# A change to a kernel

A Trainium2 kernel in raw Bass. Each change is traced through the code before it is run; then its result is given, and at the end why.

## The inputs

From the reference program:

~~~python
D_MODEL = 1024
BATCH = 1
SEQ = 512
DEPTH = 1
N_META = 16
EPS = 1e-6
NEG = -1e30
M_HEADS = 8
M_DQK = 64
M_DV = 128
M_CHUNK = 64
A_HEADS = 8
A_NOPE = 128
A_ROPE = 64
A_DV = 128
Q_LORA = 256
KV_LORA = 128
ROPE_THETA = 10000.0
Q_BLOCK = 128
N_EXPERTS = 32
TOP_K = 4
D_FF = 1024
SWIGLU_ALPHA = 1.702
SWIGLU_LIMIT = 7.0
MOE_BLOCK = 128
IN_SIZES = (M_HEADS * M_DQK, M_HEADS * M_DQK, M_HEADS * M_DV, M_HEADS * M_DV,
            2 * M_HEADS, 2 * M_HEADS, Q_LORA, KV_LORA, A_ROPE, 2 * D_MODEL)
D_IN = sum(IN_SIZES)
IN_OFFSETS = tuple(int(s) for s in np.cumsum(IN_SIZES)[:-1])
kernel_name = 'hybrid_mlstm_mla_moe_encoder'
_drawn_inputs = setup_inputs
def setup_inputs(seed: int = 0) -> dict:
    key = jax.random.key(seed)
    ks = jax.random.split(key, 22)
    f32 = jnp.float32
    def nrm(k, shape, scale):
        return jax.random.normal(k, shape, f32) * scale
    def gain(k, shape):
        return 1.0 + 0.02 * jax.random.normal(k, shape, f32)
    f_bias = jnp.linspace(3.0, 6.0, M_HEADS, dtype=f32)[None, None, :]
    return {
        'x': nrm(ks[0], (BATCH, SEQ, D_MODEL), 1.0),
        'meta_tokens': nrm(ks[1], (N_META, D_MODEL), 1.0),
        'norm_mix': gain(ks[2], (DEPTH, D_MODEL)),
        'w_in': nrm(ks[3], (DEPTH, D_MODEL, D_IN), D_MODEL ** -0.5),
        'm_b_i': nrm(ks[4], (DEPTH, 2, M_HEADS), 0.1),
        'm_b_f': f_bias + nrm(ks[5], (DEPTH, 2, M_HEADS), 0.1),
        'm_norm': gain(ks[6], (DEPTH, M_HEADS, M_DV)),
        'w_m_proj': nrm(ks[7], (DEPTH, M_HEADS * M_DV, D_MODEL), (M_HEADS * M_DV) ** -0.5),
        'a_w_uq': nrm(ks[8], (DEPTH, Q_LORA, A_HEADS, A_NOPE + A_ROPE), Q_LORA ** -0.5),
        'a_w_ukv': nrm(ks[9], (DEPTH, KV_LORA, A_HEADS, A_NOPE + A_DV), KV_LORA ** -0.5),
        'a_norm_q': gain(ks[10], (DEPTH, Q_LORA)),
        'a_norm_kv': gain(ks[11], (DEPTH, KV_LORA)),
        'w_a_proj': nrm(ks[12], (DEPTH, A_HEADS * A_DV, D_MODEL), (A_HEADS * A_DV) ** -0.5),
        'w_out': nrm(ks[13], (DEPTH, D_MODEL, D_MODEL), D_MODEL ** -0.5),
        'norm_ffn': gain(ks[14], (DEPTH, D_MODEL)),
        'w_router': nrm(ks[15], (DEPTH, D_MODEL, N_EXPERTS), D_MODEL ** -0.5),
        'b_router': nrm(ks[16], (DEPTH, N_EXPERTS), 0.01),
        'w1': nrm(ks[17], (DEPTH, N_EXPERTS, D_MODEL, 2 * D_FF), D_MODEL ** -0.5),
        'b1': nrm(ks[18], (DEPTH, N_EXPERTS, 2 * D_FF), 0.01),
        'w2': nrm(ks[19], (DEPTH, N_EXPERTS, D_FF, D_MODEL), D_FF ** -0.5),
        'b2': nrm(ks[20], (DEPTH, N_EXPERTS, D_MODEL), 0.01),
        'norm_final': gain(ks[21], (D_MODEL,)),
    }
def setup_inputs(seed=0):
    import zlib
    import numpy as np
    out = dict(_drawn_inputs(seed))
    spreads = {}
    factors = {'m_b_i': 22.425,
     'a_norm_q': 5.521,
     'a_norm_kv': 4.253,
     'b1': 21.918,
     'b2': 25.136,
     'norm_final': 7.527,
     'm_norm': 6.429,
     'norm_ffn': 2.782,
     'b_router': 3.472}
    for name, (base, spread) in spreads.items():
        noise = np.random.default_rng([zlib.crc32(name.encode()), seed]).standard_normal(out[name].shape)
        drawn = base * np.exp(spread * noise) if base else spread * noise
        out[name] = __import__('jax').numpy.asarray(drawn.astype(out[name].dtype))
    for name, factor in factors.items():
        out[name] = (out[name] * factor).astype(out[name].dtype)
    return out
~~~

## The kernel

This version passes the check below. Parts that the changes do not touch are left out, as marked.

~~~python
import numpy as np
from contextlib import ExitStack
import concourse.bass as bass
from concourse import mybir
F32 = mybir.dt.float32
BF16 = mybir.dt.bfloat16
I32 = mybir.dt.int32
ALU = mybir.AluOpType
ACT = mybir.ActivationFunctionType
AX = mybir.AxisListType
P = 128
D = 1024
KT = D // P
T = 512
META = 16
MT = T // P
TK = T + META
H = 8
PAIRS = H // 2
DQK, DV = 64, 128
NOPE, ROPE, ADV = 128, 64, 128
QL, KVL = 256, 128
E = 32
TOPK = 4
FF = 1024
BANK = 512
SLOT = 2048
SLOTS = 12
NEG = -1e30
EPS = 1e-6
C_Q, C_K, C_V, C_O = 0, 512, 1024, 2048
C_IF, C_CQ, C_CKV, C_KR, C_G = 3072, 3104, 3360, 3488, 3552
C_MISC = C_G - C_IF
CAP = 96
TT = CAP // 32
QR = D // 4
NQ = 18
MAXOVER = T * TOPK // (CAP + 1)
OVW = 24
SPARE = CAP
ROUND = 12582912.0
AT_H, AT_END = MT + 1, 2 * MT + 1
ACT_ML, DVE_ML, DVE_AT, DVE_MX = 24, 41, 21, 2
K_ID, K_ONE, K_MF, K_MB, K_US, K_IO, K_EPS, K_HALF, K_QTR, K_END = 0, 128, 256, 384, 512, 640, 672, 673, 674, 676
def constant_tables():
# ... lines 46 to 60 left out
    cos, sin = np.cos(ang).astype(np.float32), np.sin(ang).astype(np.float32)
    rope = np.stack([np.tile(cos, (4, 1)), np.concatenate([-sin, sin, -sin, sin])], 1)
    pair = np.zeros((P, MT, TOPK, 2), np.float32)
    pair[:, :, :, 0] = (np.arange(P)[:, None] + P * np.arange(MT)[None, :])[:, :, None]
    spare = np.zeros((32, NQ, E, 2), np.float32)
    spare[:, :, :, 0] = T + np.arange(32)[:, None, None] + 32 * (np.arange(NQ) % TT)[None, :, None]
    return {"c_table": c, "c_rope": np.ascontiguousarray(rope), "c_pair": pair.reshape(P, -1),
            "c_spare": spare.reshape(32, -1)}
class Steps:
    def __init__(self, eng, sem, start=0, per=None):
        self.eng, self.sem, self.start, self.per, self.n = eng, sem, start, per, 0
    def did(self, ins):
        ins.then_inc(self.sem, 1)
        self.n += 1
    def settle(self):
        self.eng.wait_ge(self.sem, self.start + self.n)
    def alone(self, ins):
        self.did(ins)
        self.settle()
    def end(self):
        assert self.per is None or self.per == self.n, (self.per, self.n)
        return self.n
def program(nc, x, meta, norm_mix, w_in, m_b_i, m_b_f, m_norm, w_m_proj, w_uq, w_ukv, a_norm_q,
            a_norm_kv, w_a_proj, w_out, norm_ffn, w_router, b_router, w1, b1, w2, b2, norm_final,
            c_table, c_rope, c_pair, c_spare, out):
    with ExitStack() as ctx:
        build(ctx, nc, x, meta, norm_mix, w_in, m_b_i, m_b_f, m_norm, w_m_proj, w_uq, w_ukv,
              a_norm_q, a_norm_kv, w_a_proj, w_out, norm_ffn, w_router, b_router, w1, b1, w2, b2,
              norm_final, c_table, c_rope, c_pair, c_spare, out)
def build(ctx, nc, x, meta, norm_mix, w_in, m_b_i, m_b_f, m_norm, w_m_proj, w_uq, w_ukv, a_norm_q,
          a_norm_kv, w_a_proj, w_out, norm_ffn, w_router, b_router, w1, b1, w2, b2, norm_final,
          c_table, c_rope, c_pair, c_spare, out):
    def sb(name, cols, dt=F32, rows=P):
        return ctx.enter_context(nc.sbuf_tensor(name, [rows, cols], dt))
    def sem(name):
        return ctx.enter_context(nc.semaphore(name))
    def dram(name, shape, dt):
        return nc.dram_tensor(name, shape, dt, kind="Internal").ap()
    def view(t, at, *dims):
        n = 1
        for d in dims:
            n *= d
        v = t[:, at:at + n]
        if len(dims) == 2:
            v = v.rearrange("p (a b) -> p a b", a=dims[0])
        elif len(dims) == 3:
            v = v.rearrange("p (a b c) -> p a b c", a=dims[0], b=dims[1])
        return v
    ct = sb("ct", K_END)
    ident, ones = ct[:, K_ID:K_ID + P], ct[:, K_ONE:K_ONE + P]
    mask_f, mask_b = ct[:, K_MF:K_MF + P], ct[:, K_MB:K_MB + P]
    before = ct[:, K_US:K_US + P]
# ... lines 113 to 115 left out
    xs = view(x_sb, 0, MT, D)
    ring = sb("ring", SLOTS * SLOT)
# ... lines 118 to 121 left out
    at_sb = sb("at_sb", H * T)
# ... lines 123 to 131 left out
    def col(*dims):
        n = 1
        for d in dims:
            n *= d
        at_small[0] += n
        assert at_small[0] <= 1800, at_small
        return view(small, at_small[0] - n, *dims)
# ... lines 139 to 152 left out
    PS = ctx.enter_context(nc.psum_tensor("PS", [P, 8, BANK], F32))
# ... lines 154 to 156 left out
    x_tile_in = [sem(f"x_tile_in{m}") for m in range(MT + 1)]
# ... lines 158 to 179 left out
    wo_in, pe_h, h_out = map(sem, ("wo_in", "pe_h", "h_out"))
    w_r_sb = sb("w_r_sb", KT * E)
    b1_sb = sb("b1_sb", 4 * QR)
    b1_bc = [view(b1_sb, n * 2 * QR, 2, QR) for n in range(2)]
    ints = sb("ints", 192, I32)
    drow_i, over_i = ints[:, 0:16], ints[:, 16:16 + 2 * OVW + 1]
    drow_by = drow_i.rearrange("p (m k) -> p m k", m=MT)
    idx4 = view(ints, 68, TT, E)
    idx_g, idx_s = [ints[:, 164 + 3 * n:167 + 3 * n] for n in range(2)], [ints[:, 170 + 3 * n:173 + 3 * n] for n in range(2)]
    idx_ov = ints[:, 176:179]
    tabs = sb("tabs", 2 * TT * E + 2 * TT + 2 * MT * TOPK)
    tab = view(tabs, 0, TT, E, 2)
    tab_ov = view(tabs, 2 * TT * E, TT, 2)
    pair = tabs[:, 2 * TT * E + 2 * TT:].rearrange("p (m k v) -> p m k v", m=MT, k=TOPK)
    b_r, top8, n_gt, cnt, n_over, cum_over = col(E), col(MT, 8), col(MT), col(E), col(E), col(E)
    ov_e, ov_b, drow_f = col(OVW), col(OVW), col(MT, TOPK)
    gT = view(uT_sb, 0, T)
    zeros = view(at_sb, 2 * D, D)
    waits_passed = sem("waits_passed")
    zeros_ready, spare_zeroed = sem("zeros_ready"), sem("spare_zeroed")
    gains_in, wr_in, xt_ready, xt_stored, pe_xt, xtT_ready, pe_lg = map(sem, (
        "gains_in", "wr_in", "xt_ready", "xt_stored", "pe_xt", "xtT_ready", "pe_lg"))
    ex_in, ex_ready, sel_ready, pe_pos, rows_ready, table_ready, spare_in, placed, tab_in, idx4_ready = map(sem, (
        "ex_in", "ex_ready", "sel_ready", "pe_pos", "rows_ready", "table_ready", "spare_in", "placed", "tab_in", "idx4_ready"))
    g_all_ready, pe_gT, gT_ready, pe_b2, b2_added, acc_in = map(sem, ("g_all_ready", "pe_gT", "gT_ready", "pe_b2", "b2_added", "acc_in"))
    chunk_in = [sem(f"chunk_in{c}") for c in range(SLOTS)]
    xg_in, y_out, b1_in = [[sem(f"{name}{n}") for n in range(2)] for name in ("xg_in", "y_out", "b1_in")]
    idx_ready, pe_tx, xgT_ready, w1_used, w2_used, pe_hid, hid_used = map(sem, (
        "idx_ready", "pe_tx", "xgT_ready", "w1_used", "w2_used", "pe_hid", "hid_used"))
    g_ready, s_ready, act_ready, pe_ta, actT_ready, pe_y, y_ready = map(sem, (
        "g_ready", "s_ready", "act_ready", "pe_ta", "actT_ready", "pe_y", "y_ready"))
    tabo_in, idx_ov_ready = sem("tabo_in"), sem("idx_ov_ready")
    expert_steps = sem("expert_steps")
    out_ready, out_stored = sem("out_ready"), sem("out_stored")
    def slot(n):
        return n * SLOT
    w_misc = view(ring, slot(0), KT, C_MISC)
# ... lines 217 to 230 left out
    DEC = 9 * T
    def dec_f(hh, j):
        return view(ring, slot(3) + hh * DEC + j * T, T)
    def dec_b(hh, j):
        return view(ring, slot(3) + hh * DEC + (5 + j) * T, T)
    def diagonal(hh, d):
        at = slot(3) + hh * DEC + d * 5 * T
        return view(ring, at, MT, T + P)[:, :, 0:P]
# ... lines 239 to 254 left out
    sg = view(ring, slot(11), 2, T)
    mix_tmp = view(ring, slot(11) + 2 * T, T)
    w_o = view(ring, slot(4), KT, D)
    xt_dram = dram("xt_dram", [(T + SPARE) * 4, QR], F32)
    acc_dram = dram("acc_dram", [(T + SPARE) * 4, QR], F32)
    tab_dram = dram("tab_dram", [32 * NQ * E, 2], F32)
    xt_rows = xt_dram.rearrange("(t c) n -> t (c n)", c=4)
    acc_rows = acc_dram.rearrange("(t c) n -> t (c n)", c=4)
    tab_by = tab_dram.rearrange("(p q e) v -> p q e v", p=32, q=NQ)
    win = w_in.rearrange("(k p) n -> p k n", p=P)
    wuq = w_uq.rearrange("(k p) h n -> p k h n", p=P)
# ... lines 266 to 278 left out
    xg = [view(mix_sb, n * TT * QR, TT, QR) for n in range(2)]
# ... lines 280 to 282 left out
    y_sb = [view(hm_sb, (1 + n) * TT * QR, TT, QR) for n in range(2)]
# ... lines 284 to 286 left out
    CHUNK_SLOT = [0, 1, 2, 3, 8, 9, 10, 11, 4, 5, 6, 7]
# ... lines 288 to 291 left out
    def bank(b):
        return PS[:, b, :]
    def group(pe, out, pairs):
        for n, (w, r) in enumerate(pairs):
            last = nc.tensor.matmul(out, w, r, start=n == 0, stop=n == len(pairs) - 1)
        return last
    def passed(eng):
        eng.sem_inc(waits_passed, 1)
    def overflow(eng):
        eng.wait_ge(table_ready, 1)
        return eng.value_load(over_i[0:1, 2 * OVW:2 * OVW + 1], min_val=0, max_val=MAXOVER)
    block = ctx.enter_context(nc.Block())
    @block.sync
    def _(sp):
# ... lines 306 to 312 left out
        def load_ml(i, again):
            if again:
                sp.wait_ge(pe_k, i)
            sp.dma_start(wq_s, win[:, :, bass.ds(i * P + C_Q, P)]).then_inc(ml_w[0], 16)
            sp.dma_start(wk_s, win[:, :, bass.ds(i * P + C_K, P)]).then_inc(ml_w[0], 16)
            if again:
                sp.wait_ge(pe_v, i)
            sp.dma_start(wv_s, win[:, :, bass.ds(i * (2 * DV) + C_V, 2 * DV)]).then_inc(ml_w[1], 16)
            if again:
                sp.wait_ge(pe_o, i * 2)
            sp.dma_start(wo_s, win[:, :, bass.ds(i * (2 * DV) + C_O, 2 * DV)]).then_inc(ml_w[2], 16)
# ... lines 324 to 327 left out
        def load_at(i, again):
            if again:
                sp.wait_ge(pe_av2, i)
            for k in range(2):
                for c, w0, w in ((0, 0, NOPE), (2 * NOPE, NOPE, ROPE)):
                    sp.dma_start(w_q[:, k, c:c + 2 * w].rearrange("p (h n) -> p h n", h=2),
                                 wuq[:, k, bass.ds(i * 2, 2), w0:w0 + w]).then_inc(at_w, 16)
            sp.dma_start(w_kv, wukv[:, bass.ds(i * (2 * (NOPE + ADV)), 2 * (NOPE + ADV))]).then_inc(at_w, 16)
# ... lines 336 to 348 left out
        def load_w1(k, e):
            sp.dma_start(w1_c[k].rearrange("p c n -> p (c n)"),
                         w1v[:, bass.ds(e, 1), k, :].rearrange("p e n -> p (e n)")).then_inc(chunk_in[k], 16)
        def load_w2(c, e):
            sp.dma_start(w2_c[c], w2v[:, bass.ds(e, 1), 2 * c:2 * c + 2, :].rearrange("p e k n -> p (e k) n")).then_inc(chunk_in[8 + c], 16)
        def load_b1(n, e):
            for j in range(4):
                sp.dma_start(b1_bc[n][32 * j:32 * j + 32], b1_cols[bass.ds(e, 1), :, j, :].rearrange("e c n -> (e c) n").partition_broadcast(32)).then_inc(b1_in[n], 16)
        def load_up(i, n, e):
            for k in range(KT):
                if k < KT - 1:
                    sp.wait_ge(w1_used, i * (KT - 1) + (k + 2 - KT))
                else:
                    sp.wait_ge(pe_hid, i)
                load_w1(k, e)
                if k == 0:
                    load_b1(n, e)
        def load_down(i, e):
            for c in range(4):
                if c < 3:
                    sp.wait_ge(w2_used, i * 3 + (c - 2))
                else:
                    sp.wait_ge(pe_y, i)
                load_w2(c, e)
        for k in range(KT):
            load_w1(k, 0)
        load_b1(0, 0)
        sp.wait_ge(pe_h, 2 * MT)
        for c in range(4):
            load_w2(c, 0)
# ... lines 379 to 385 left out
        with sp.If(over > 0):
            with sp.Fori(0, over) as n:
                sp.wait_ge(y_out[0], n * 48 + 24 * E)
                expert = sp.value_load(over_i[0:1, bass.ds(n, 1)], min_val=0, max_val=E - 1)
                first = sp.value_load(over_i[0:1, bass.ds(n + OVW, 1)], min_val=0, max_val=NQ - TT)
                for j in range(4):
                    sp.dma_start(tab_ov[32 * j:32 * j + 32], tab_by[:, bass.ds(first, TT), bass.ds(expert, 1), :].rearrange("p q e v -> p q (e v)")).then_inc(tabo_in, 16)
                load_up(n + E, 0, expert)
                load_down(n + E, expert)
        sp.wait_ge(y_out[0], over * 48 + 24 * E)
        sp.wait_ge(y_out[1], 24 * E)
        for m in range(MT):
            sp.dma_start(xs[:, m, :], acc_rows[m * P:(m + 1) * P, :]).then_inc(x_tile_in[m], 16)
        for m in range(MT):
            sp.wait_ge(out_ready, m + 1)
            sp.dma_start(out[m * P:(m + 1) * P, :], xt[:, m, :]).then_inc(out_stored, 16)
        sp.wait_ge(out_stored, 16 * MT)
    @block.gpsimd
    def _(pool):
        st = Steps(pool, pool_steps)
# ... lines 406 to 416 left out
        for m in range(MT + 1):
            r = P if m < MT else META
            pool.wait_ge(sumsq_x, m + 1)
            st.alone(nc.gpsimd.tensor_scalar(rstd[0:r, m:m + 1], ss[0:r, m:m + 1], 1.0 / D, EPS, ALU.mult, ALU.add))
            nc.gpsimd.tensor_tensor(rstd[0:r, m:m + 1], rstd[0:r, m:m + 1], half_col[0:r, :], ALU.pow).then_inc(rstd_ready, 1)
        pool.wait_ge(misc_in, 16)
        for n in range(4):
# ... lines 424 to 428 left out
            st.did(nc.gpsimd.tensor_copy(w_kr[:, 1, :, ROPE * n + hr:ROPE * (n + 1)], w_misc[:, :, kr0:kr0 + hr]))
        st.settle()
        pool.sem_inc(pad_ready, 1)
        nc.gpsimd.memset(zeros, 0.0).then_inc(zeros_ready, 1)
        pool.wait_ge(zeros_ready, 1)
        for rows in (xt_rows, acc_rows):
            pool.dma_start(rows[T:T + SPARE, :], zeros[0:SPARE, :]).then_inc(spare_zeroed, 16)
        base = st.end()
        pool.wait_ge(m_stored, 16)
        nc.gpsimd.memset(v_sb[:, :, :, DV:DV + 1], 1.0).then_inc(ones_ready, 1)
        with pool.Fori(0, PAIRS) as i:
            st = Steps(pool, pool_steps, i * 2 + base, 2)
# ... lines 441 to 444 left out
            for hh in range(2):
                pool.wait_ge(hss_ready, i * 2 + (hh + 1))
                passed(pool)
                st.alone(nc.gpsimd.tensor_scalar(hrs[:, hh, :], hss[:, hh, :], 1.0 / DV, EPS, ALU.mult, ALU.add))
                nc.gpsimd.tensor_tensor(hrs[:, hh, :], hrs[:, hh, :], half_bc, ALU.pow).then_inc(hrs_ready, 1)
            pool.wait_ge(decay_ready, i * 2 + 2)
            st.end()
# ... lines 452 to 463 left out
        st = Steps(pool, pool_steps, base_p)
        pool.dma_start(pair.rearrange("p m k v -> p (m k v)"), c_pair).then_inc(wr_in, 16)
        pool.dma_start(w_r, w_router.rearrange("(k p) n -> p k n", p=P)).then_inc(wr_in, 16)
        pool.dma_start(b_r, b_router.partition_broadcast(P)).then_inc(wr_in, 16)
        pool.dma_start(tab_by.rearrange("p q e v -> p (q e v)"), c_spare).then_inc(spare_in, 16)
        pool.wait_ge(ao_ready, H + 1)
        pool.dma_start(b2_sb[0:E, :], b2).then_inc(wr_in, 16)
        for m in range(MT):
            pool.wait_ge(sumsq_x, AT_H + m + 1)
            st.alone(nc.gpsimd.tensor_scalar(rstd[:, m:m + 1], ss[:, m:m + 1], 1.0 / D, EPS, ALU.mult, ALU.add))
            nc.gpsimd.tensor_tensor(rstd[:, m:m + 1], rstd[:, m:m + 1], half_col, ALU.pow).then_inc(rstd_ready, 1)
        for m in range(MT):
            pool.wait_ge(xt_ready, m + 1)
            pool.dma_start(xt_rows[m * P:(m + 1) * P, :], xt[:, m, :]).then_inc(xt_stored, 16)
        pool.wait_ge(spare_in, 16)
        for k in range(TOPK):
            pool.wait_ge(rows_ready, k + 1)
            for m in range(MT):
                n = m * TOPK + k
                pool.indirect_dma_start(out=tab_dram, out_offset=bass.IndirectOffsetOnAxis(ap=drow_i[:, n:n + 1], axis=0),
                                        in_=pair[:, m, k, :], in_offset=None).then_inc(placed, 16)
        pool.wait_ge(placed, 16 * MT * TOPK)
        for j in range(4):
            pool.dma_start(tab[32 * j:32 * j + 32].rearrange("p q e v -> p (q e v)"),
                           tab_by[:, 0:TT].rearrange("p q e v -> p (q e v)")).then_inc(tab_in, 16)
        pool.wait_ge(xt_stored, 16 * MT)
        pool.wait_ge(pe_h, 2 * MT)
        pool.wait_ge(idx4_ready, 1)
        def gather(n, idx):
            for t in range(TT):
                pool.indirect_dma_start(out=xg[n][:, t, :], out_offset=None, in_=xt_dram,
                                        in_offset=bass.IndirectOffsetOnAxis(ap=idx[:, t:t + 1], axis=0)).then_inc(xg_in[n], 16)
        def add_rows(n, idx):
            for t in range(TT):
                pool.indirect_dma_start(out=acc_dram, out_offset=bass.IndirectOffsetOnAxis(ap=idx[:, t:t + 1], axis=0),
                                        in_=y_sb[n][:, t, :], in_offset=None, compute_op=ALU.add).then_inc(y_out[n], 16)
        def gather_expert(n, e, at, again=True):
            if again:
                pool.wait_ge(pe_tx, e * 2 - 2)
                passed(pool)
            nc.gpsimd.tensor_copy(idx_g[n].unsqueeze(2), idx4[:, :, bass.ds(e, 1)]).then_inc(idx_ready, 1)
            pool.wait_ge(idx_ready, at)
            passed(pool)
            gather(n, idx_g[n])
        def add_expert(n, e, at, again=True):
            pool.wait_ge(y_ready, e + 2)
            if again:
                pool.wait_ge(y_out[1 - n], (e + n) * 24)
            passed(pool)
            nc.gpsimd.tensor_copy(idx_s[n].unsqueeze(2), idx4[:, :, bass.ds(e, 1)]).then_inc(idx_ready, 1)
            pool.wait_ge(idx_ready, at)
            passed(pool)
            add_rows(n, idx_s[n])
        for e in range(4):
            gather_expert(e % 2, e, e + 1, e >= 2)
        pool.wait_ge(acc_in, 16 * MT)
        for e in range(2):
            add_expert(e, e, 2 * e + 5, e > 0)
            gather_expert(e, e + 4, 2 * e + 6)
        with pool.Fori(1, E // 2 - 2) as i:
            for n in range(2):
                add_expert(n, i * 2 + n, i * 4 + (5 + 2 * n))
                gather_expert(n, i * 2 + (4 + n), i * 4 + (6 + 2 * n))
        for e in range(E - 4, E):
            add_expert(e % 2, e, e + E + 1)
        over = overflow(pool)
        with pool.If(over > 0):
            with pool.Fori(0, over) as n:
                pool.wait_ge(idx_ov_ready, n + 1)
                pool.wait_ge(y_out[0], n * 48 + 24 * E)
                pool.wait_ge(y_out[1], 24 * E)
                passed(pool)
                gather(0, idx_ov)
                pool.wait_ge(y_ready, n + (E + 2))
                passed(pool)
                add_rows(0, idx_ov)
        for m in range(MT):
            pool.wait_ge(sumsq_x, AT_END + m + 1)
            st.alone(nc.gpsimd.tensor_scalar(rstd[:, m:m + 1], ss[:, m:m + 1], 1.0 / D, EPS, ALU.mult, ALU.add))
            nc.gpsimd.tensor_tensor(rstd[:, m:m + 1], rstd[:, m:m + 1], half_col, ALU.pow).then_inc(rstd_ready, 1)
    @block.scalar
    def _(act):
        st = Steps(act, act_steps)
        for m in range(MT + 1):
            r = P if m < MT else META
            src = xs[:, m, :] if m < MT else meta_sb[0:META, :]
            act.wait_ge(x_tile_in[m], 16)
            act.wait_ge(sumsq_x, m)
            nc.scalar.activation(junk[0:r, 0:D], src, ACT.Square, accum_out=ss[0:r, m:m + 1]).then_inc(sumsq_x, 1)
        act.wait_ge(sumsq_x, MT + 1)
        act.wait_ge(minus_abs, 1)
        st.alone(nc.scalar.activation(g_tmp[64:128, :], g_tmp[64:128, :], ACT.Exp))
        nc.scalar.activation(g_tmp[64:128, :], g_tmp[64:128, :], ACT.Ln, bias=ct[64:128, K_ONE:K_ONE + 1]).then_inc(soft_ready, 1)
        act.wait_ge(m_ready, 1)
        nc.scalar.activation(g_tmp[0:64, :], g_tmp[0:64, :], ACT.Exp, scale=-1.0).then_inc(em_rows, 1)
# ... lines 559 to 621 left out
        def gates(j, more):
            for n in range(4):
                act.wait_ge(pe_g, j * 4 + (n + 1))
                if n % 2 == 0:
                    act.wait_ge(mix_ready, j + 1)
                    nc.scalar.activation(sg[:, n // 2, :], bank(n), ACT.Sigmoid).then_inc(sig_ready, 1)
                if more:
                    src = (win, wmp, win, wap)[n]
                    at = (C_G, 0, C_G + D, 0)[n]
                    act.dma_start(w_g[n], src[:, :, bass.ds(j * P + (at + P), P)]).then_inc(gx_w[n], 16)
# ... lines 632 to 634 left out
        st = Steps(act, act_steps, base)
        for m in range(MT):
            act.wait_ge(h_out, 2 * (m + 1))
            act.wait_ge(sumsq_x, AT_H + m)
            nc.scalar.activation(sq_junk, xs[:, m, :], ACT.Square, accum_out=ss[:, m:m + 1]).then_inc(sumsq_x, 1)
        act.wait_ge(sumsq_x, AT_END)
        for m in range(MT):
            for g in range(2):
                act.wait_ge(pe_xt, 2 * m + g + 1)
                nc.scalar.copy(xtT[:, 4 * g:4 * g + 4, m * P:(m + 1) * P], bank(2 * m + g).rearrange("p (a b) -> p a b", a=4)).then_inc(xtT_ready, 1)
        act.wait_ge(ex_in, 1)
        nc.scalar.activation(ex, ex, ACT.Exp).then_inc(ex_ready, 1)
        act.wait_ge(pe_gT, 1)
        nc.scalar.copy(gT[0:E, :], PS[0:E, 2, :]).then_inc(gT_ready, 1)
        def turned_x(e, n):
            for h in range(2):
                act.wait_ge(pe_tx, e * 2 + (h + 1))
                nc.scalar.copy(xgT[n].rearrange("p (j h) (t c) -> p h t j c", h=2, t=TT)[:, h],
                               bank(3 + h)[:, 0:TT * P].rearrange("p (t j c) -> p t j c", t=TT, j=4)).then_inc(xgT_ready, 1)
        def turned_act(e):
            for h in range(2):
                act.wait_ge(pe_ta, e * 2 + (h + 1))
                nc.scalar.copy(actT.rearrange("p (j h) (t c) -> p h t j c", h=2, t=TT)[:, h],
                               bank(6 + h)[:, 0:TT * P].rearrange("p (t j c) -> p t j c", t=TT, j=4)).then_inc(actT_ready, 1)
        def sigmoid(e):
            act.wait_ge(g_ready, e + 1)
            nc.scalar.activation(s_sb, g_sb, ACT.Sigmoid, scale=1.702).then_inc(s_ready, 1)
        def y_rows(e, n, stored):
            act.wait_ge(pe_y, e + 1)
            if stored is not None:
                act.wait_ge(y_out[n], stored)
            nc.scalar.copy(y_sb[n], PS[:, 3:3 + TT, 0:QR]).then_inc(y_ready, 1)
        act.sem_inc(y_ready, 1)
        turned_x(0, 0)
        turned_x(1, 1)
        sigmoid(0)
        for m in range(MT):
            act.wait_ge(b2_added, m + 1)
            act.dma_start(acc_rows[m * P:(m + 1) * P, :], xs[:, m, :]).then_inc(acc_in, 16)
        for e in range(2):
            turned_act(e)
            turned_x(e + 2, e)
# ... lines 677 to 694 left out
                turned_act(n + E)
                y_rows(n + E, 0, n * 48 + 24 * E)
        for m in range(MT):
            act.wait_ge(x_tile_in[m], 32)
            act.wait_ge(sumsq_x, AT_END + m)
            nc.scalar.activation(sq_junk, xs[:, m, :], ACT.Square, accum_out=ss[:, m:m + 1]).then_inc(sumsq_x, 1)
    @block.vector
    def _(dve):
        st = Steps(dve, dve_steps)
        def scale(i, hh):
            dve.wait_ge(hrs_ready, i * 2 + (hh + 1))
            r = hrs[:, hh, :].unsqueeze(2).broadcast_to([P, MT, DV])
            nc.vector.tensor_tensor(h_sb[:, hh], h_sb[:, hh], r, ALU.mult).then_inc(h_ready, 1)
        def gated(i, hh):
            dve.wait_ge(pe_t, i * 2 + (hh + 1))
            nc.vector.scalar_tensor_tensor(hmT[:, bass.ds(i * 2 + hh, 1), :], bank(1 + hh).unsqueeze(1), g_pair[:, hh:hh + 1],
                                           o_sb[:, hh:hh + 1, :], ALU.mult, ALU.mult).then_inc(t_used, 1)
        def turned(m, g):
            c, w = (m * P, P) if m < MT else (T, META)
            src = bank(2 * (m % 2) + g)[:, 0:4 * w].rearrange("p (a b) -> p a b", a=4)
            gain = g_mix[:, 4 * g:4 * g + 4].unsqueeze(2).broadcast_to([P, 4, w])
            dve.wait_ge(pe_ut, 2 * m + g + 1)
            nc.vector.tensor_tensor(uT[:, 4 * g:4 * g + 4, c:c + w], src, gain, ALU.mult).then_inc(ut_ready, 1)
        for m in range(MT + 1):
            r = P if m < MT else META
            src = xs[:, m, :] if m < MT else meta_sb[0:META, :]
            dve.wait_ge(rstd_ready, m + 1)
            dve.wait_ge(x_tile_in[m], 16)
            if m >= 2:
                dve.wait_ge(pe_ut, 2 * (m - 1))
            nc.vector.tensor_scalar(un[0:r, m % 2, :], src, rstd[0:r, m:m + 1], None, ALU.mult).then_inc(un_ready, 1)
            if m == 1:
                dve.wait_ge(small_in, 128)
# ... lines 728 to 823 left out
            def output_gate(hh):
                dve.wait_ge(oexp_ready, i * 2 + (hh + 1))
                st.alone(nc.vector.tensor_scalar(o_sb[:, hh, :], o_sb[:, hh, :], 1.0, None, ALU.add))
                nc.vector.reciprocal(o_sb[:, hh, :], o_sb[:, hh, :]).then_inc(o_used, 1)
# ... lines 828 to 848 left out
            dve.wait_ge(t_used, i * 2 + 3)
            st.end()
        base += DVE_ML * PAIRS
        dve.wait_ge(spare_zeroed, 32)
        with dve.Fori(0, PAIRS) as i:
            st = Steps(dve, dve_steps, i * DVE_AT + base, DVE_AT)
            dve.wait_ge(pe_aq, i * 2 + 2)
# ... lines 856 to 865 left out
            for n in range(2 * MT + 4):
                if n < 2 * MT:
                    dve.wait_ge(pe_sc, i * 8 + (n + 1))
                    s2 = PS[:, 2 * (n % 2):2 * (n % 2) + 2, :].rearrange("p a b -> p (a b)")[:, 0:TK]
                    st.alone(nc.vector.reduce_max(neg_max[:, n:n + 1], s2, AX.X))
                    nc.vector.tensor_scalar(neg_max[:, n:n + 1], neg_max[:, n:n + 1], -(NOPE + ROPE) ** -0.5, None, ALU.mult).then_inc(max_ready, 1)
                if 0 < n <= 2 * MT:
                    k = n - 1
                    dve.wait_ge(exp_ready, i * 8 + (k + 1))
                    st.alone(nc.vector.reciprocal(row_inv[:, k:k + 1], row_sum[:, k:k + 1]))
                    nc.vector.tensor_scalar(pr[:, k % 3, :], pr[:, k % 3, :], row_inv[:, k:k + 1], None, ALU.mult).then_inc(p_ready, 1)
                if n in (MT + 1, 2 * MT + 1):
                    dve.wait_ge(pe_pt, i * 8 + (n - 1))
                    nc.vector.tensor_copy(prT[0:META, MT, :], PS[0:META, 6, :]).then_inc(ptm_ready, 1)
                if n in (MT + 3, 2 * MT + 3):
                        hh = (n - MT - 3) // MT
                        dve.wait_ge(pe_ao, i * 2 + (hh + 1))
                        nc.vector.tensor_copy(attT[:, bass.ds(i * 2 + hh, 1), :], bank(7).unsqueeze(1)).then_inc(ao_ready, 1)
            dve.wait_ge(ao_ready, i * 2 + 3)
            st.end()
# ... lines 886 to 897 left out
        st = Steps(dve, dve_steps, base)
# ... lines 899 to 909 left out
        def over_m(v):
            return v.unsqueeze(2).broadcast_to([P, MT, E])
        def over_t(v):
            return v.unsqueeze(1).broadcast_to([P, MT, E])
        V = nc.vector
# ... lines 915 to 938 left out
        st.settle()
        dve.wait_ge(pe_pos, 1)
        st.did(V.tensor_copy(pos, bank(1)[:, 0:MT * E].rearrange("p (a b) -> p a b", a=MT)))
        st.did(V.tensor_copy(cnt, bank(1)[:, MT * E:(MT + 1) * E]))
# ... lines 943 to 947 left out
        for k in range(TOPK):
# ... lines 949 to 954 left out
            st.settle()
            V.tensor_copy(drow_by[:, :, k], drow_f[:, :, k]).then_inc(rows_ready, 1)
        st.alone(V.tensor_scalar(n_over, cnt, 1.0 / CAP, -(1.0 + (CAP - 1) / 2) / CAP, ALU.mult, ALU.add))
        st.alone(V.tensor_scalar(n_over, n_over, ROUND, -ROUND, ALU.add, ALU.add))
# ... lines 959 to 969 left out
        st.did(V.tensor_scalar(over_i[:, OVW:2 * OVW], ov_b, float(NQ - TT), 0.0, ALU.min, ALU.max))
        st.settle()
        V.tensor_copy(over_i[:, 2 * OVW:2 * OVW + 1], cum_over[:, E - 1:E]).then_inc(table_ready, 1)
        dve.wait_ge(tab_in, 64)
        V.tensor_scalar(idx4, tab[:, :, :, 0], 4.0, ct[:, K_QTR:K_QTR + 1], ALU.mult, ALU.add).then_inc(idx4_ready, 1)
        def activate(e, n, biases, gates):
            st = Steps(dve, expert_steps, e * 3)
            bias = [b1_bc[n][:, c, :].unsqueeze(1).broadcast_to([P, TT, QR]) for c in range(2)]
            dve.wait_ge(b1_in[n], biases)
            dve.wait_ge(pe_hid, e + 1)
            st.did(V.tensor_tensor(g_sb, PS[:, 0:TT, 0:QR], bias[0], ALU.add))
            V.tensor_tensor(l_sb, PS[:, 0:TT, QR:2 * QR], bias[1], ALU.add).then_inc(hid_used, 1)
            st.settle()
            V.tensor_scalar(g_sb, g_sb, 7.0, None, ALU.min).then_inc(g_ready, 1)
            dve.wait_ge(hid_used, e + 1)
            st.alone(V.tensor_scalar(l_sb, l_sb, -7.0, 7.0, ALU.max, ALU.min))
            dve.wait_ge(g_ready, e + 1)
            st.alone(V.scalar_tensor_tensor(l_sb, l_sb, 1.0, g_sb, ALU.add, ALU.mult))
            dve.wait_ge(s_ready, e + 1)
            for t in range(TT):
                V.scalar_tensor_tensor(act_sb[:, t, :], l_sb[:, t, :], gates(t), s_sb[:, t, :], ALU.mult, ALU.mult).then_inc(act_ready, 1)
            dve.wait_ge(act_ready, e * TT + TT)
        activate(0, 0, 64, lambda t: tab[:, t, 0, 1:2])
        for m in range(MT):
            dve.wait_ge(pe_b2, m + 1)
            b = 3 + 2 * (m % 2)
            V.tensor_tensor(xs[:, m, :], xs[:, m, :], PS[:, b:b + 2, :].rearrange("p a b -> p (a b)"), ALU.add).then_inc(b2_added, 1)
        activate(1, 1, 64, lambda t: tab[:, t, 1, 1:2])
        with dve.Fori(1, E // 2) as i:
# ... lines 999 to 1001 left out
        with dve.If(over > 0):
            with dve.Fori(0, over) as n:
                dve.wait_ge(tabo_in, n * 64 + 64)
                V.tensor_scalar(idx_ov, tab_ov[:, :, 0], 4.0, ct[:, K_QTR:K_QTR + 1], ALU.mult, ALU.add).then_inc(idx_ov_ready, 1)
                activate(n + E, 0, n * 64 + (32 * E + 64), lambda t: tab_ov[:, t, 1:2])
        for m in range(MT):
            dve.wait_ge(rstd_ready, AT_END + m + 1)
            V.scalar_tensor_tensor(xt[:, m, :], xs[:, m, :], rstd[:, m:m + 1], gain_l, ALU.mult, ALU.mult).then_inc(out_ready, 1)
    @block.tensor
    def _(pe):
# ... lines 1012 to 1021 left out
        def with_u(out, w, c0=0, c1=T):
            return group(pe, out, [(w[:, k], uT[:, k, c0:c1]) for k in range(KT)])
# ... lines 1024 to 1190 left out
        def turn_x(e, n, gathers):
            pe.wait_ge(xg_in[n], gathers)
            for h in range(2):
                for t in range(TT):
                    last = nc.tensor.transpose(PS[:, 3 + h, t * P:(t + 1) * P], xg[n][:, t, h * P:(h + 1) * P], ident)
                last.then_inc(pe_tx, 1)
        def turn_act(e):
            pe.wait_ge(act_ready, e * TT + TT)
            for h in range(2):
                for t in range(TT):
                    last = nc.tensor.transpose(PS[:, 6 + h, t * P:(t + 1) * P], act_sb[:, t, h * P:(h + 1) * P], ident)
                last.then_inc(pe_ta, 1)
        def up_start(e):
            pe.wait_ge(xgT_ready, e * 2 + 2)
            passed(pe)
        def up(e, n, k):
            pe.wait_ge(chunk_in[k], e * 16 + 16)
            for t in range(TT):
                for j in range(4):
                    last = nc.tensor.matmul(PS[32 * j:32 * j + 32, t, :].rearrange("p (c n) -> p c n", c=2), xgT[n][:, k, 32 * t:32 * t + 32],
                                            w1_c[k][:, :, j * QR:(j + 1) * QR], start=k == 0, stop=k == KT - 1)
            last.then_inc(pe_hid if k == KT - 1 else w1_used, 1)
        def down(e):
            pe.wait_ge(actT_ready, e * 2 + 2)
            pe.wait_ge(y_ready, e + 1)
            for k in range(KT):
                if k % 2 == 0:
                    pe.wait_ge(chunk_in[8 + k // 2], e * 16 + 16)
                for t in range(TT):
                    for j in range(4):
                        last = nc.tensor.matmul(PS[32 * j:32 * j + 32, 3 + t, 0:QR], actT[:, k, 32 * t:32 * t + 32],
                                                w2_c[k // 2][:, k % 2, j * QR:(j + 1) * QR], start=k == 0, stop=k == KT - 1)
                if k % 2 == 1:
                    last.then_inc(pe_y if k == KT - 1 else w2_used, 1)
        TURN = 4
# ... lines 1226 to 1270 left out
_CORE = ["norm_mix", "w_in", "m_b_i", "m_b_f", "m_norm", "w_m_proj", "a_w_uq", "a_w_ukv", "a_norm_q",
         "a_norm_kv", "w_a_proj", "w_out", "norm_ffn", "w_router", "b_router", "w1", "b1", "w2", "b2"]
def kernel(**inputs):
# ... lines 1274 to 1281 left out
    args = [nc.dram_tensor(f"in_{n}", a.shape, mybir.dt.from_np(a.dtype), kind="ExternalInput").ap() for n, a in arrays.items()]
    out = nc.dram_tensor("out_dram", (T, D), F32, kind="ExternalOutput").ap()
# ... lines 1284 to 1287 left out
~~~

## The check

Each version is built for the chip and then run in the instruction-level simulator with its race detector on. The run must end, and the outputs must be finite and agree with the reference within bounds. A version can fail by a data race, a semaphore race, a deadlock, NaN or inf, wrong values, a read of memory that it has not written, or a refusal by the build. The simulator fills memory that was never written with NaN and refuses most reads of bytes that still belong to an earlier tile. The race detector takes semaphore waits and drains, with what follows from them, as order. Queue order serves between TensorE's matmuls and transposes, except in the row-tile case below; on another engine it does not order a compute instruction's write after an earlier compute instruction's read, whatever the distance. It also counts as data races, when nothing orders them, two engines on one PSUM bank and 32-partition quadrant, reads included; two matmuls from different row tiles of one tiling mode into one bank and quadrant; and two Pool instructions in which different Q7 cores both read or both write the same 16 partitions, the cores being counted from each operand's start partition. A wait on an engine's compute instruction covers its earlier compute instructions. Most reads of SBUF or PSUM bytes last written under another tensor's name are refused, padding included.

## Change 1, to the kernel above

~~~diff
--- before.py
+++ after.py
@@ -37,7 +37,6 @@
 NQ = 18
 MAXOVER = T * TOPK // (CAP + 1)
 OVW = 24
-SPARE = CAP
 ROUND = 12582912.0
 AT_H, AT_END = MT + 1, 2 * MT + 1
 ACT_ML, DVE_ML, DVE_AT, DVE_MX = 24, 41, 21, 2
@@ -61,9 +60,9 @@
     cos, sin = np.cos(ang).astype(np.float32), np.sin(ang).astype(np.float32)
     rope = np.stack([np.tile(cos, (4, 1)), np.concatenate([-sin, sin, -sin, sin])], 1)
     pair = np.zeros((P, MT, TOPK, 2), np.float32)
-    pair[:, :, :, 0] = (np.arange(P)[:, None] + P * np.arange(MT)[None, :])[:, :, None]
+    pair[:, :, :, 0] = TOPK * (np.arange(P)[:, None] + P * np.arange(MT)[None, :])[:, :, None] + np.arange(TOPK)
     spare = np.zeros((32, NQ, E, 2), np.float32)
-    spare[:, :, :, 0] = T + np.arange(32)[:, None, None] + 32 * (np.arange(NQ) % TT)[None, :, None]
+    spare[:, :, :, 0] = TOPK * T + np.arange(32)[:, None, None] + 32 * (np.arange(NQ) % TT)[None, :, None]
     return {"c_table": c, "c_rope": np.ascontiguousarray(rope), "c_pair": pair.reshape(P, -1),
             "c_spare": spare.reshape(32, -1)}
 class Steps:
@@ -181,12 +180,12 @@
     w_r_sb = sb("w_r_sb", KT * E)
     b1_sb = sb("b1_sb", 4 * QR)
     b1_bc = [view(b1_sb, n * 2 * QR, 2, QR) for n in range(2)]
-    ints = sb("ints", 192, I32)
+    ints = sb("ints", 288, I32)
     drow_i, over_i = ints[:, 0:16], ints[:, 16:16 + 2 * OVW + 1]
     drow_by = drow_i.rearrange("p (m k) -> p m k", m=MT)
-    idx4 = view(ints, 68, TT, E)
-    idx_g, idx_s = [ints[:, 164 + 3 * n:167 + 3 * n] for n in range(2)], [ints[:, 170 + 3 * n:173 + 3 * n] for n in range(2)]
-    idx_ov = ints[:, 176:179]
+    idx_x, idx_y = view(ints, 68, TT, E), view(ints, 164, TT, E)
+    idx_g, idx_s = [ints[:, 260 + 3 * n:263 + 3 * n] for n in range(2)], [ints[:, 266 + 3 * n:269 + 3 * n] for n in range(2)]
+    idx_ov = [ints[:, 272 + 3 * n:275 + 3 * n] for n in range(2)]
     tabs = sb("tabs", 2 * TT * E + 2 * TT + 2 * MT * TOPK)
     tab = view(tabs, 0, TT, E, 2)
     tab_ov = view(tabs, 2 * TT * E, TT, 2)
@@ -194,14 +193,13 @@
     b_r, top8, n_gt, cnt, n_over, cum_over = col(E), col(MT, 8), col(MT), col(E), col(E), col(E)
     ov_e, ov_b, drow_f = col(OVW), col(OVW), col(MT, TOPK)
     gT = view(uT_sb, 0, T)
-    zeros = view(at_sb, 2 * D, D)
     waits_passed = sem("waits_passed")
-    zeros_ready, spare_zeroed = sem("zeros_ready"), sem("spare_zeroed")
+    xg_zeroed = sem("xg_zeroed")
     gains_in, wr_in, xt_ready, xt_stored, pe_xt, xtT_ready, pe_lg = map(sem, (
         "gains_in", "wr_in", "xt_ready", "xt_stored", "pe_xt", "xtT_ready", "pe_lg"))
-    ex_in, ex_ready, sel_ready, pe_pos, rows_ready, table_ready, spare_in, placed, tab_in, idx4_ready = map(sem, (
-        "ex_in", "ex_ready", "sel_ready", "pe_pos", "rows_ready", "table_ready", "spare_in", "placed", "tab_in", "idx4_ready"))
-    g_all_ready, pe_gT, gT_ready, pe_b2, b2_added, acc_in = map(sem, ("g_all_ready", "pe_gT", "gT_ready", "pe_b2", "b2_added", "acc_in"))
+    ex_in, ex_ready, sel_ready, pe_pos, rows_ready, table_ready, spare_in, placed, tab_in, idx_xy_ready = map(sem, (
+        "ex_in", "ex_ready", "sel_ready", "pe_pos", "rows_ready", "table_ready", "spare_in", "placed", "tab_in", "idx_xy_ready"))
+    g_all_ready, pe_gT, gT_ready, pe_b2, b2_added = map(sem, ("g_all_ready", "pe_gT", "gT_ready", "pe_b2", "b2_added"))
     chunk_in = [sem(f"chunk_in{c}") for c in range(SLOTS)]
     xg_in, y_out, b1_in = [[sem(f"{name}{n}") for n in range(2)] for name in ("xg_in", "y_out", "b1_in")]
     idx_ready, pe_tx, xgT_ready, w1_used, w2_used, pe_hid, hid_used = map(sem, (
@@ -210,6 +208,8 @@
         "g_ready", "s_ready", "act_ready", "pe_ta", "actT_ready", "pe_y", "y_ready"))
     tabo_in, idx_ov_ready = sem("tabo_in"), sem("idx_ov_ready")
     expert_steps = sem("expert_steps")
+    y_tile_in = [sem(f"y_tile_in{m}") for m in range(MT)]
+    y_pair, h_done = sem("y_pair"), sem("h_done")
     out_ready, out_stored = sem("out_ready"), sem("out_stored")
     def slot(n):
         return n * SLOT
@@ -255,11 +255,12 @@
     sg = view(ring, slot(11), 2, T)
     mix_tmp = view(ring, slot(11) + 2 * T, T)
     w_o = view(ring, slot(4), KT, D)
-    xt_dram = dram("xt_dram", [(T + SPARE) * 4, QR], F32)
-    acc_dram = dram("acc_dram", [(T + SPARE) * 4, QR], F32)
+    xt_dram = dram("xt_dram", [T * 4, QR], F32)
+    y_dram = dram("y_dram", [T * TOPK * 4, QR], F32)
     tab_dram = dram("tab_dram", [32 * NQ * E, 2], F32)
     xt_rows = xt_dram.rearrange("(t c) n -> t (c n)", c=4)
-    acc_rows = acc_dram.rearrange("(t c) n -> t (c n)", c=4)
+    y_rows_of = y_dram.rearrange("(t k c) n -> t k (c n)", k=TOPK, c=4)
+    y_back = [view(ring, slot(2 * m), TOPK, D) for m in range(MT)]
     tab_by = tab_dram.rearrange("(p q e) v -> p q e v", p=32, q=NQ)
     win = w_in.rearrange("(k p) n -> p k n", p=P)
     wuq = w_uq.rearrange("(k p) h n -> p k h n", p=P)
@@ -395,7 +396,8 @@
         sp.wait_ge(y_out[0], over * 48 + 24 * E)
         sp.wait_ge(y_out[1], 24 * E)
         for m in range(MT):
-            sp.dma_start(xs[:, m, :], acc_rows[m * P:(m + 1) * P, :]).then_inc(x_tile_in[m], 16)
+            for k in range(0, TOPK, 2):
+                sp.dma_start(y_back[m][:, k:k + 2, :], y_rows_of[m * P:(m + 1) * P, k:k + 2, :]).then_inc(y_tile_in[m], 16)
         for m in range(MT):
             sp.wait_ge(out_ready, m + 1)
             sp.dma_start(out[m * P:(m + 1) * P, :], xt[:, m, :]).then_inc(out_stored, 16)
@@ -429,10 +431,6 @@
             st.did(nc.gpsimd.tensor_copy(w_kr[:, 1, :, ROPE * n + hr:ROPE * (n + 1)], w_misc[:, :, kr0:kr0 + hr]))
         st.settle()
         pool.sem_inc(pad_ready, 1)
-        nc.gpsimd.memset(zeros, 0.0).then_inc(zeros_ready, 1)
-        pool.wait_ge(zeros_ready, 1)
-        for rows in (xt_rows, acc_rows):
-            pool.dma_start(rows[T:T + SPARE, :], zeros[0:SPARE, :]).then_inc(spare_zeroed, 16)
         base = st.end()
         pool.wait_ge(m_stored, 16)
         nc.gpsimd.memset(v_sb[:, :, :, DV:DV + 1], 1.0).then_inc(ones_ready, 1)
@@ -475,6 +473,9 @@
         for m in range(MT):
             pool.wait_ge(xt_ready, m + 1)
             pool.dma_start(xt_rows[m * P:(m + 1) * P, :], xt[:, m, :]).then_inc(xt_stored, 16)
+        pool.wait_ge(pe_h, 2 * MT)
+        for n in range(2):
+            nc.gpsimd.memset(xg[n], 0.0).then_inc(xg_zeroed, 1)
         pool.wait_ge(spare_in, 16)
         for k in range(TOPK):
             pool.wait_ge(rows_ready, k + 1)
@@ -487,57 +488,64 @@
             pool.dma_start(tab[32 * j:32 * j + 32].rearrange("p q e v -> p (q e v)"),
                            tab_by[:, 0:TT].rearrange("p q e v -> p (q e v)")).then_inc(tab_in, 16)
         pool.wait_ge(xt_stored, 16 * MT)
-        pool.wait_ge(pe_h, 2 * MT)
-        pool.wait_ge(idx4_ready, 1)
+        pool.wait_ge(xg_zeroed, 2)
+        pool.wait_ge(idx_xy_ready, 2)
         def gather(n, idx):
             for t in range(TT):
                 pool.indirect_dma_start(out=xg[n][:, t, :], out_offset=None, in_=xt_dram,
-                                        in_offset=bass.IndirectOffsetOnAxis(ap=idx[:, t:t + 1], axis=0)).then_inc(xg_in[n], 16)
-        def add_rows(n, idx):
+                                        in_offset=bass.IndirectOffsetOnAxis(ap=idx[:, t:t + 1], axis=0),
+                                        bounds_check=T * 4 - 1, oob_is_err=False).then_inc(xg_in[n], 16)
+        def put_rows(n, idx):
             for t in range(TT):
-                pool.indirect_dma_start(out=acc_dram, out_offset=bass.IndirectOffsetOnAxis(ap=idx[:, t:t + 1], axis=0),
-                                        in_=y_sb[n][:, t, :], in_offset=None, compute_op=ALU.add).then_inc(y_out[n], 16)
+                pool.indirect_dma_start(out=y_dram, out_offset=bass.IndirectOffsetOnAxis(ap=idx[:, t:t + 1], axis=0),
+                                        in_=y_sb[n][:, t, :], in_offset=None,
+                                        bounds_check=T * TOPK * 4 - 1, oob_is_err=False).then_inc(y_out[n], 16)
         def gather_expert(n, e, at, again=True):
             if again:
                 pool.wait_ge(pe_tx, e * 2 - 2)
                 passed(pool)
-            nc.gpsimd.tensor_copy(idx_g[n].unsqueeze(2), idx4[:, :, bass.ds(e, 1)]).then_inc(idx_ready, 1)
+            nc.gpsimd.tensor_copy(idx_g[n].unsqueeze(2), idx_x[:, :, bass.ds(e, 1)]).then_inc(idx_ready, 1)
             pool.wait_ge(idx_ready, at)
             passed(pool)
             gather(n, idx_g[n])
-        def add_expert(n, e, at, again=True):
+        def put_expert(n, e, at, stored):
             pool.wait_ge(y_ready, e + 2)
-            if again:
-                pool.wait_ge(y_out[1 - n], (e + n) * 24)
+            if stored is not None:
+                pool.wait_ge(y_out[n], stored)
             passed(pool)
-            nc.gpsimd.tensor_copy(idx_s[n].unsqueeze(2), idx4[:, :, bass.ds(e, 1)]).then_inc(idx_ready, 1)
+            nc.gpsimd.tensor_copy(idx_s[n].unsqueeze(2), idx_y[:, :, bass.ds(e, 1)]).then_inc(idx_ready, 1)
             pool.wait_ge(idx_ready, at)
             passed(pool)
-            add_rows(n, idx_s[n])
+            put_rows(n, idx_s[n])
         for e in range(4):
             gather_expert(e % 2, e, e + 1, e >= 2)
-        pool.wait_ge(acc_in, 16 * MT)
         for e in range(2):
-            add_expert(e, e, 2 * e + 5, e > 0)
+            put_expert(e, e, 2 * e + 5, None)
             gather_expert(e, e + 4, 2 * e + 6)
         with pool.Fori(1, E // 2 - 2) as i:
             for n in range(2):
-                add_expert(n, i * 2 + n, i * 4 + (5 + 2 * n))
+                put_expert(n, i * 2 + n, i * 4 + (5 + 2 * n), i * 48)
                 gather_expert(n, i * 2 + (4 + n), i * 4 + (6 + 2 * n))
         for e in range(E - 4, E):
-            add_expert(e % 2, e, e + E + 1)
+            put_expert(e % 2, e, e + E + 1, 48 * (e // 2))
         over = overflow(pool)
         with pool.If(over > 0):
             with pool.Fori(0, over) as n:
-                pool.wait_ge(idx_ov_ready, n + 1)
+                pool.wait_ge(idx_ov_ready, n * 4 + 4)
                 pool.wait_ge(y_out[0], n * 48 + 24 * E)
                 pool.wait_ge(y_out[1], 24 * E)
                 passed(pool)
-                gather(0, idx_ov)
+                gather(0, idx_ov[0])
                 pool.wait_ge(y_ready, n + (E + 2))
                 passed(pool)
-                add_rows(0, idx_ov)
-        for m in range(MT):
+                put_rows(0, idx_ov[1])
+        for m in range(MT + 1):
+            if m < MT:
+                pool.wait_ge(y_tile_in[m], 32)
+                nc.gpsimd.tensor_tensor(y_back[m][:, 2, :], y_back[m][:, 2, :], y_back[m][:, 3, :], ALU.add).then_inc(y_pair, 1)
+            if m == 0:
+                continue
+            m -= 1
             pool.wait_ge(sumsq_x, AT_END + m + 1)
             st.alone(nc.gpsimd.tensor_scalar(rstd[:, m:m + 1], ss[:, m:m + 1], 1.0 / D, EPS, ALU.mult, ALU.add))
             nc.gpsimd.tensor_tensor(rstd[:, m:m + 1], rstd[:, m:m + 1], half_col, ALU.pow).then_inc(rstd_ready, 1)
@@ -668,9 +676,6 @@
         turned_x(0, 0)
         turned_x(1, 1)
         sigmoid(0)
-        for m in range(MT):
-            act.wait_ge(b2_added, m + 1)
-            act.dma_start(acc_rows[m * P:(m + 1) * P, :], xs[:, m, :]).then_inc(acc_in, 16)
         for e in range(2):
             turned_act(e)
             turned_x(e + 2, e)
@@ -695,7 +700,7 @@
                 turned_act(n + E)
                 y_rows(n + E, 0, n * 48 + 24 * E)
         for m in range(MT):
-            act.wait_ge(x_tile_in[m], 32)
+            act.wait_ge(h_done, 3 * m + 3)
             act.wait_ge(sumsq_x, AT_END + m)
             nc.scalar.activation(sq_junk, xs[:, m, :], ACT.Square, accum_out=ss[:, m:m + 1]).then_inc(sumsq_x, 1)
     @block.vector
@@ -849,7 +854,6 @@
             dve.wait_ge(t_used, i * 2 + 3)
             st.end()
         base += DVE_ML * PAIRS
-        dve.wait_ge(spare_zeroed, 32)
         with dve.Fori(0, PAIRS) as i:
             st = Steps(dve, dve_steps, i * DVE_AT + base, DVE_AT)
             dve.wait_ge(pe_aq, i * 2 + 2)
@@ -970,8 +974,14 @@
         st.did(V.tensor_scalar(over_i[:, OVW:2 * OVW], ov_b, float(NQ - TT), 0.0, ALU.min, ALU.max))
         st.settle()
         V.tensor_copy(over_i[:, 2 * OVW:2 * OVW + 1], cum_over[:, E - 1:E]).then_inc(table_ready, 1)
+        def rows_of(v, x_rows, y_rows):
+            V.tensor_scalar(y_rows, v, 4.0, ct[:, K_QTR:K_QTR + 1], ALU.mult, ALU.add).then_inc(idx_xy_ready, 1)
+            dve.wait_ge(idx_xy_ready, 1)
+            st.alone(V.tensor_scalar(v, v, 0.25, -0.375, ALU.mult, ALU.add))
+            st.alone(V.tensor_scalar(v, v, ROUND, -ROUND, ALU.add, ALU.add))
+            V.tensor_scalar(x_rows, v, 4.0, ct[:, K_QTR:K_QTR + 1], ALU.mult, ALU.add).then_inc(idx_xy_ready, 1)
         dve.wait_ge(tab_in, 64)
-        V.tensor_scalar(idx4, tab[:, :, :, 0], 4.0, ct[:, K_QTR:K_QTR + 1], ALU.mult, ALU.add).then_inc(idx4_ready, 1)
+        rows_of(tab[:, :, :, 0], idx_x, idx_y)
         def activate(e, n, biases, gates):
             st = Steps(dve, expert_steps, e * 3)
             bias = [b1_bc[n][:, c, :].unsqueeze(1).broadcast_to([P, TT, QR]) for c in range(2)]
@@ -1002,9 +1012,29 @@
         with dve.If(over > 0):
             with dve.Fori(0, over) as n:
                 dve.wait_ge(tabo_in, n * 64 + 64)
-                V.tensor_scalar(idx_ov, tab_ov[:, :, 0], 4.0, ct[:, K_QTR:K_QTR + 1], ALU.mult, ALU.add).then_inc(idx_ov_ready, 1)
+                v = tab_ov[:, :, 0]
+                V.tensor_scalar(idx_ov[1], v, 4.0, ct[:, K_QTR:K_QTR + 1], ALU.mult, ALU.add).then_inc(idx_ov_ready, 1)
+                dve.wait_ge(idx_ov_ready, n * 4 + 1)
+                V.tensor_scalar(v, v, 0.25, -0.375, ALU.mult, ALU.add).then_inc(idx_ov_ready, 1)
+                dve.wait_ge(idx_ov_ready, n * 4 + 2)
+                V.tensor_scalar(v, v, ROUND, -ROUND, ALU.add, ALU.add).then_inc(idx_ov_ready, 1)
+                dve.wait_ge(idx_ov_ready, n * 4 + 3)
+                V.tensor_scalar(idx_ov[0], v, 4.0, ct[:, K_QTR:K_QTR + 1], ALU.mult, ALU.add).then_inc(idx_ov_ready, 1)
                 activate(n + E, 0, n * 64 + (32 * E + 64), lambda t: tab_ov[:, t, 1:2])
-        for m in range(MT):
+        def whole(m):
+            dve.wait_ge(b2_added, MT)
+            for k in range(3):
+                dve.wait_ge(y_tile_in[m], 16 if k < 2 else 32)
+                if k == 2:
+                    dve.wait_ge(y_pair, m + 1)
+                V.tensor_tensor(xs[:, m, :], xs[:, m, :], y_back[m][:, k, :], ALU.add).then_inc(h_done, 1)
+                dve.wait_ge(h_done, 3 * m + k + 1)
+        for m in range(MT + 1):
+            if m < MT:
+                whole(m)
+            if m == 0:
+                continue
+            m -= 1
             dve.wait_ge(rstd_ready, AT_END + m + 1)
             V.scalar_tensor_tensor(xt[:, m, :], xs[:, m, :], rstd[:, m:m + 1], gain_l, ALU.mult, ALU.mult).then_inc(out_ready, 1)
     @block.tensor
~~~

### Trace

1. The diff in order.
 - `SPARE` goes.
 - `pair` holds 4·token+k; spare entries hold 2048+slot.
 - `ints` grows from 192 to 288 columns, with `idx_x`, `idx_y` and two `idx_ov`.
 - `zeros`, `zeros_ready`, `spare_zeroed`, `acc_in` go; `xg_zeroed`, `y_tile_in[4]`, `y_pair`, `h_done` arrive.
 - `acc_dram` becomes `y_dram` (8192 rows of 256); `xt_dram` shrinks to 2048 rows; `y_back` views ring slots 0 to 7.
 - SP reads back two DMAs per tile into `y_back[m]`.
 - Pool loses the zeroing, clears `xg`, uses bounds-checked gathers and plain scatters, waits on `y_out[n]`, and adds `y_back` rows 2 and 3.
 - ACT loses the stores to `acc_dram` and waits on `h_done`.
 - DVE loses the `spare_zeroed` wait, gains `rows_of`, four overflow index steps, and `whole(m)`.

2. Index layout. `idx_x` is 68..163, `idx_y` 164..259, `idx_g` 260..265, `idx_s` 266..271, `idx_ov` 272..277, all below 288. Growth is 384 bytes a partition, small.

3. Does the index arithmetic recover the token? For v = 4t+k, `0.25, -0.375` gives t-0.375, t-0.125, t+0.125, t+0.375, and adding and subtracting 12582912 rounds each to t. Middle trip: v=1027 gives 256.375, then 256, then 1024 plus the quarter column. A spare v=2048 gives 511.625, rounded to 512, then index 2048, above the limit 2047; its y index is 8192, above 8191. v=2143 is also outside both. The last real v=2047 gives 511 and at most 2047 for x, 8191 for y, assuming `K_QTR` holds 0..3; its table lines are left out, though the old index used the same column with the same factor.

4. `rows_of` on DVE. The y conversion increments `idx_xy_ready` to 1 and is waited for before `v` is overwritten; both in-place steps use `st.alone`; the final one raises the count to 2. Pool waits for 2, so it cannot start between them. `tab` gates sit in element 1, so the in-place change misses them. Closed.

5. Could a skipped gather row expose unwritten bytes in `xg`? Pool waits `pe_h` for `2 * MT`, memsets both views of `mix_sb`, and waits `xg_zeroed, 2` before any gather. The same `pe_h` value guarded the old gathers against earlier use of `mix_sb`. Skipped rows later hold an earlier expert's finite rows under the same name. Their outputs are skipped by the scatter bound. The memsets are Pool, SBUF only, both on all partitions and on disjoint columns.

6. Is every `y_dram` row written before readback? Each token has four choices, each with its own (t,k) row, and each choice belongs to one expert's slot. First pass covers slots 0..95; overflow windows `first` cover the rest, and NQ·32 = 576 exceeds 512 slots. The rows are distinct, so plain writes from different experts need no mutual order, unlike the old accumulates. The DVE lines computing slots are partly left out; the printed change does not alter them.

7. Reuse of `idx_s[n]` and the scatter waits. Experts 0 and 1 take no wait because each uses a fresh buffer. At i=1, n=0, one earlier put has added 3·16=48, and the wait is 48. At i=7 it is 336 after seven puts. The last calls, e=30 and 31, wait 48·15=720 after fifteen puts. Each is the full total on that buffer's semaphore, so no later in-flight DMA can help meet it. `idx_ready` targets keep the sequence 5,6,7,8 and so on.

8. Overflow loop. DVE waits for n·4+1, +2, +3 after successive steps; Pool waits n·4+4 before reading `idx_ov[0]` and `[1]`. In the next trip SP refills `tab_ov` only after `y_out[0]` reaches the previous trip's total, which follows Pool's wait on all four steps. DVE's rewrite follows `tabo_in`. Closed.

9. Removed blocks. `spare_zeroed` protected the `zeros` part of `at_sb`; with memset and DMAs gone, nothing needs it. The old stores of `xs` had ACT wait on `b2_added`; now `whole` waits `b2_added, MT`, and `xs` keeps the residual plus bias term in SBUF. No DMA now reads or rewrites it at the end.

10. Ring at the end. `y_back[m]` takes 4096 columns from slot 2m, so slots 0..7. These held w1 chunks 0..3 and w2 chunks. SP first waits `y_out[0] >= over·48+768` and `y_out[1] >= 768`, which follow Pool's `y_ready` waits and thereby the last PE reads. The DRAM scatters have fully landed too.

11. Readback. SP issues, for m=0, `y_back[0][:, 0:2]` then `y_back[0][:, 2:4]`, each `.then_inc(y_tile_in[m], 16)`, with no wait between. The semaphore goes to 32 in total. Pool waits 32 before adding rows 2 and 3: the full total, sound.

12. DVE's `whole(m)` has `dve.wait_ge(y_tile_in[m], 16 if k < 2 else 32)`. Does 16 mean rows 0 and 1 have landed? The Trainium skill's DMA page says a DMA's 16 engines finish independently and that two in-flight DMAs sharing one semaphore can fill each other's counts; completion is not FIFO per issuing engine. Eight increments from each DMA, or all sixteen from the second, satisfy it. For m=0, k=0 DVE then reads `y_back[0][:, 0, :]` while the first DMA may still be writing it. Nothing else orders it: `b2_added` is much older, and `y_pair` is waited only at k=2. The same holds at k=1 and for m=1, 2, 3.

13. Does an earlier mechanism hide it? Pool's wait for 32 reaches DVE only through `y_pair` at k=2, after both partial reads. SP waits on nothing between the two issues. So the wait of 16 can be met by different increments, on every run that reaches the tail.

14. Remaining tail order. `y_pair` orders Pool's row-2 write before DVE reads it. `h_done` goes 3m+1, +2, +3 with DVE waiting each time, and ACT waits 3m+3. Pool does pair(0), pair(1), then rstd(0); DVE does whole(0), whole(1), then output 0; whole(1) needs only pair(1), which precedes Pool's wait for sums. The last trip has no pair. No cycle.

15. Weighing. Indices, bounds, zeroing, buffer reuse and tail progress close. The remaining fault is the partial wait of 16 on a semaphore that two unordered DMAs raise to 32. It shows as an ambiguous wait first, with the unordered read of `y_back` as its consequence. The forecast is a semaphore race at `y_tile_in`; values could well come out right if the DMAs happened to finish in order.

Verdict before the run: it fails with a semaphore race (chance of passing: 6 in 100).

### Result

The version failed with a semaphore race.

~~~text
SemaphoreRace: DVE (I-2601) waits for semaphore $248 y_tile_in0 >= 16, which can be met by SP (I-620) (incremented it to 16) and also by SP (I-621) (incremented it to 32): on hardware the wait may pass after either.
~~~

## Trying a fix

Step 12 found this fault. DVE (I-2601) is `whole(0)` waiting for `y_tile_in0` at 16; SP (I-620) and SP (I-621) are the two readback DMAs that raise it to 16 and 32. Only 32 proves rows 0 and 1 landed, so DVE needs that total for every `k`.

~~~diff
--- before.py
+++ after.py
@@ -1025,5 +1025,5 @@
             dve.wait_ge(b2_added, MT)
             for k in range(3):
-                dve.wait_ge(y_tile_in[m], 16 if k < 2 else 32)
+                dve.wait_ge(y_tile_in[m], 32)
                 if k == 2:
                     dve.wait_ge(y_pair, m + 1)
~~~

Each `y_tile_in[m]` receives exactly two increments of 16, so 32 needs both DMAs complete, for all four tiles. SP issues all readbacks before it waits on `out_ready`, so the larger count cannot deadlock. No semaphore is added, and the `y_pair` and `h_done` counts stay the same. What remains is a second fault hidden behind this one, in the bounds-checked gathers and scatters or in a left-out buffer alias; the printed waits show none. Chance of passing: 88 in 100.

The patched version passed the check.

The pass confirms the named cause: once DVE waits for both readback DMAs, no semaphore race or other fault is reported; the patched version was not run on a chip. The patch cures the fault but orders more than it needs: rows 0 and 1 now wait for rows 2 and 3 too. A separate count for the first DMA, in SP's `.then_inc` and the waits of DVE and Pool, would keep that overlap.

## Why change 1 failed

The deciding rule is that of the Trainium skill's DMA page, as in step 12: an intermediate count does not tell which bytes have landed. Before the change each tile came back in one DMA on `x_tile_in[m]`, whose first 16, from the initial load, was long settled, and ACT's wait for 32 was the full total. By that page a chip would be harmed too: DVE could add stale ring bytes from `y_back` into `xs` (not run).

The trace in hindsight. The forecast before the run was right. Steps 11 and 12 decided it: two DMAs on one semaphore, total 32, and a wait for 16. Step 13 correctly found that Pool's wait for 32 reaches DVE only at k=2.

The recount agrees: three scatters of 16 give 48 per put, 336 after seven, 720 after fifteen, 768 per buffer after sixteen; v=1027 gives 256.375, and 2047 gives 511.375.

Step 3 leans on the unprinted `K_QTR` column, and step 6 on slot-computing lines left out in part. The patched version keeps the index arithmetic, bounded gathers, `xg` clearing and scatters unchanged, so its pass settles those doubts for the checker's inputs.

To carry over. When a readback is split into several DMAs on one semaphore, check that every wait asks for the total of all those in flight; a consumer that is to start on the first part alone needs a separate semaphore, or a second DMA that is ordered after that consumer's wait or after the first DMA's full count.
